# A change to a kernel

A Trainium2 kernel in Tile. Each change is traced through the code before it is run; then its result is given, and at the end why.

## The inputs

From the reference program:

~~~python
D_MODEL = 1024
BATCH = 1
SEQ = 512
DEPTH = 1
DEC_BATCH = 8
DEC_SEQ = 1
PAST_LEN = 1024
PAGE_SIZE = 128
SSM_W = D_MODEL // 2
SSM_GROUP = 16
SSM_GROUPS = SSM_W // SSM_GROUP
SSM_STATE = 64
HEAD_DIM = 64
N_HEADS = (D_MODEL - SSM_W) // HEAD_DIM
KV_HEADS = 2
Q_PER_KV = N_HEADS // KV_HEADS
NSA_W = N_HEADS * HEAD_DIM
MIX_W = SSM_W + NSA_W
KV_W = KV_HEADS * HEAD_DIM
CMP_BLOCK = 32
CMP_STRIDE = 16
CMP_HID = 2 * HEAD_DIM
SLC_BLOCK = 64
TOP_N = 16
N_LOCAL_BLOCKS = 2
WINDOW = 512
Q_BLOCK = 128
ROPE_THETA = 500000.0
ROPE_DIM = HEAD_DIM // 4
RMS_EPS = 1e-6
NEG_INF = -1e30
IN_W = 2 * SSM_W + 2 * NSA_W + 6 * KV_W + 3 * N_HEADS
IN_SPLITS = (SSM_W, 2 * SSM_W, 2 * SSM_W + NSA_W, 2 * SSM_W + 2 * NSA_W, 2 * SSM_W + 2 * NSA_W + 6 * KV_W)
kernel_name = 'hymba_s5_nsa_decode_step'
~~~

The reference program's inputs, by name, type and shape:

~~~text
x_prompt: float32 [1, 512, 1024]
x_sample: float32 [8, 1, 1024]
cache_kv: float32 [1, 80, 128, 4, 2, 64]
cache_win: float32 [1, 8, 512, 2, 2, 64]
state_ssm_re: float32 [1, 8, 32, 64]
state_ssm_im: float32 [1, 8, 32, 64]
page_table: int32 [8, 8]
norm_w: float32 [1, 1024]
w_in: float32 [1, 1024, 2840]
gate_b: float32 [1, 8, 3]
q_norm_w: float32 [1, 64]
k_norm_w: float32 [1, 3, 64]
cmp_pe: float32 [1, 2, 32, 64]
cmp_w1: float32 [1, 2, 2048, 128]
cmp_b1: float32 [1, 2, 128]
cmp_w2: float32 [1, 2, 128, 64]
ssm_lam_re: float32 [1, 32, 64]
ssm_lam_im: float32 [1, 32, 64]
ssm_log_step: float32 [1, 32]
ssm_b_re: float32 [1, 32, 64, 16]
ssm_b_im: float32 [1, 32, 64, 16]
ssm_c_re: float32 [1, 32, 16, 64]
ssm_c_im: float32 [1, 32, 16, 64]
ssm_d: float32 [1, 512]
w_glu: float32 [1, 512, 1024]
w_out: float32 [1, 1024, 1024]
~~~

## The kernel

This version passes the check below. Parts that the changes do not touch are left out, as marked.

~~~python
import math
from contextlib import ExitStack
import concourse.bass as bass
import concourse.tile as tile
from concourse import mybir
from concourse._compat import with_exitstack
F32 = mybir.dt.float32
F32R = mybir.dt.float32r
BF16 = mybir.dt.bfloat16
I32 = mybir.dt.int32
AF = mybir.ActivationFunctionType
ALU = mybir.AluOpType
AX = mybir.AxisListType
AFTER = mybir.DependencyInfo(mybir.DependencyClass.Sync, mybir.DependencyReason.DATA)
PSUM = bass.MemoryType.PSUM
# ... lines 16 to 36 left out
):
    nc = tc.nc
    G, T = nc.gpsimd, nc.tensor
# ... lines 40 to 50 left out
    V, S = PsumFirst(nc.vector), PsumFirst(nc.scalar)
# ... lines 52 to 62 left out
    def pt_(name, cols=1024, dt=F32, parts=128):
        return big.tile([parts, cols], dt, tag="P", name=nm(name), bufs=NP)
# ... lines 65 to 68 left out
    def st(shape, name, dt=F32, bufs=1, tag=None):
        n = nm(name)
        return sm.tile(shape, dt, tag=tag or n, name=n, bufs=bufs)
# ... lines 72 to 80 left out
    def pb(use):
        tag = ROUTE[use]
        return psum.tile([128, 512], F32, tag=tag, name=nm(tag), bufs=BANKS[tag])
# ... lines 84 to 87 left out
        T.matmul(out, ah, bh, start=start, stop=False, skip_group_check=True)
        T.matmul(out, al, bh, start=False, stop=False, skip_group_check=True)
        T.matmul(out, ah, bl, start=False, stop=stop, skip_group_check=True)
# ... lines 91 to 131 left out
        for _ in range(n):
# ... lines 133 to 181 left out
        tiles = []
# ... lines 183 to 224 left out
    def row_table(i):
# ... lines 226 to 230 left out
        if i % 2:
            S.copy(rsT[:, 128 * i - 128:128 * i + 128], pr[0][:, 128 * i - 128:128 * i + 128])
        return (c_,)
    xsT = st([128, 64], "xsT", tag="xsT")
    def sample_scale():
# ... lines 236 to 239 left out
        V.tensor_tensor(xsT.rearrange("p (k n) -> p k n", n=8), p[:, 0:64].rearrange("p (k n) -> p k n", n=8),
                        nwT.unsqueeze(2).to_broadcast([128, 8, 8]), op=ALU.mult)
        return (i_,)
    def sample_split():
        for kp in range(4):
            dst = h3(hTh[kp])[:, :, 512:520]
            p3 = xsT[:, 16 * kp:16 * kp + 16].rearrange("p (k n) -> p k n", n=8)
            S.copy(dst, p3)
            i_ = V.tensor_tensor(h3(hTl[kp])[:, :, 512:520], p3, dst.bitcast(F32), op=ALU.subtract)
# ... lines 249 to 263 left out
    with ExitStack() as s_:
        for i_ in tail:
            s_.enter_context(tc.issue_after(i_.ins))
        Wu.append(prep(256))
    last["x"] = last["split"]
    def chan_mm(W, evac_b, evac_a, first=False):
        A = pb("a")
        if first:
            for k in range(8):
                for c2 in range(2):
                    csl = slice(128 * c2, 128 * c2 + 128)
# ... lines 275 to 278 left out
            for k in range(8):
                for c2 in range(2):
                    csl = slice(128 * c2, 128 * c2 + 128)
# ... lines 282 to 285 left out
        for c2 in range(2):
            csl = slice(128 * c2, 128 * c2 + 128)
# ... lines 288 to 301 left out
    def u_mm(wc, W):
        ts = [k3("uT", 528) for _ in range(2)]
# ... lines 304 to 314 left out
        for c2 in range(2):
# ... lines 316 to 322 left out
            U.append(tv)
# ... lines 324 to 332 left out
    identb = st([128, 128], "identb", BF16)
    with tc.issue_after(last["x"].ins):
        V.tensor_copy(identb, ident)
    identr = st([128, 128], "identr", F32R)
    with tc.issue_after(last["x"].ins):
        V.tensor_copy(identr, ident)
    causb = st([128, 128], "causb", BF16)
    with tc.issue_after(last["x"].ins):
        V.tensor_copy(causb, cst[:, C_CAUS:C_CAUS + 128])
    cmaskb = st([128, 4, 32], "cmaskb", BF16)
    with tc.issue_after(last["x"].ins):
        V.tensor_copy(cmaskb.rearrange("p a b -> p (a b)"), cst[:, C_CMASK:C_CMASK + 128])
    kvt = [big.tile([128, 768], F32, tag="kv", name=f"kvt{i}", bufs=5) for i in range(4)]
    kvs = big.tile([8, 768], F32, tag="kv", name="kvs", bufs=5)
# ... lines 347 to 354 left out
    def put(i, c, src, copy):
        n, kv_, qk_ = rowset(i)
        if c < 2:
            copy(qk_[:, 256 * c:256 * c + 256], src[:, 0:256])
            return
        kd = c - 2
        copy(kv_[:, 256 * kd:256 * kd + 256], src[:, 0:256])
# ... lines 362 to 366 left out
    def qkv_prep(c):
        n = QKV[c][1]
        pz = pb("ph")
        def use(raw, k0, nk):
            for k in range(k0, k0 + nk):
                q = k % 4
                T.matmul(pz[32 * q:32 * q + 8, :n], xsT[:, 8 * k:8 * k + 8], raw[:, k - k0], start=(k < 4), stop=(k >= 4),
                         skip_group_check=True, tile_position=(0, 32 * q))
        W = prep(*QKV[c], use=use)
        zs = k3("zs", n, 8)
        S.copy(zs, pz[0:8, :n])
        for q in range(1, 4):
            V.tensor_tensor(zs, pz[32 * q:32 * q + 8, :n], zs, op=ALU.add)
        put(4, c, zs, S.copy)
        return W
    def qkv_mm(c, W):
        n = QKV[c][1]
        for i in range(4):
            tsl = slice(128 * i, 128 * i + 128)
# ... lines 386 to 393 left out
    with tc.issue_after(last["x"].ins):
        V.tensor_copy(lsb.rearrange("p (a n) -> p a n", n=64), ls.unsqueeze(2).to_broadcast([16, 2, 64]))
# ... lines 396 to 416 left out
    def exp_exact(out, x, n, r):
# ... lines 418 to 420 left out
        V.tensor_scalar(n, n, MAGIC, None, op0=ALU.subtract)
# ... lines 422 to 424 left out
        V.tensor_scalar(n, n, 127.0, 8388608.0, op0=ALU.add, op1=ALU.mult)
# ... lines 426 to 429 left out
        V.scalar_tensor_tensor(out, out, 1.0, pw2.bitcast(F32), op0=ALU.add, op1=ALU.mult)
    exp_exact(dt_, spT[:, 34:50], t1, t2)
    V.tensor_tensor(nr, lr, dt_, op=ALU.mult)
    V.tensor_tensor(ang, li, dt_, op=ALU.mult)
    exp_exact(mag, nr, t1, t2)
    V.tensor_scalar(t2, ang, 1.0 / (2 * pi), MAGIC, op0=ALU.mult, op1=ALU.add)
    V.tensor_scalar(t2, t2, MAGIC, None, op0=ALU.subtract)
# ... lines 437 to 442 left out
    V.tensor_scalar(ur, t1, 1536.0, None, op0=ALU.add)
    V.tensor_scalar(ur, ur, 1536.0, None, op0=ALU.subtract)
    V.tensor_tensor(ui, t1, ur, op=ALU.subtract)
# ... lines 446 to 448 left out
    S.activation(cs, t2, AF.Sin, bias=hpi, scale=-1.0)
# ... lines 450 to 454 left out
    UW = [st([128, 16, NE], "UW", bufs=2, tag="Ssl") for _ in range(2)]
    gk = lambda t: t.rearrange("p (g k) -> p g k", k=NE)
    th_, tn = k2("th", 16 * NE), k2("tn", 16 * NE)
    kb = kk8.unsqueeze(1).to_broadcast([128, 16, NE])
    V.tensor_tensor(gk(th_), ur.unsqueeze(2).to_broadcast([128, 16, NE]), kb, op=ALU.mult)
    V.tensor_scalar(tn, th_, 1.0 / (2 * pi), MAGIC, op0=ALU.mult, op1=ALU.add)
    V.tensor_scalar(tn, tn, MAGIC, None, op0=ALU.subtract)
# ... lines 462 to 464 left out
    V.tensor_tensor(gk(tn), ui.unsqueeze(2).to_broadcast([128, 16, NE]), kb, op=ALU.mult)
    V.tensor_tensor(th_, th_, tn, op=ALU.add)
# ... lines 467 to 469 left out
    S.activation(UW[0].rearrange("p g k -> p (g k)"), tn, AF.Sin, bias=hpi, scale=-1.0)
    V.tensor_tensor(ar, mag, cs, op=ALU.mult)
    V.tensor_tensor(ai, mag, sn, op=ALU.mult)
    V.tensor_tensor(den, lr, lr, op=ALU.mult)
    V.tensor_tensor(t1, li, li, op=ALU.mult)
    V.tensor_tensor(den, den, t1, op=ALU.add)
    V.reciprocal(den, den)
    V.tensor_scalar(nr, ar, 1.0, None, op0=ALU.subtract)
    V.tensor_tensor(t1, nr, lr, op=ALU.mult)
    V.tensor_tensor(t2, ai, li, op=ALU.mult)
    V.tensor_tensor(t1, t1, t2, op=ALU.add)
    V.tensor_tensor(fr, t1, den, op=ALU.mult)
    V.tensor_tensor(t1, ai, lr, op=ALU.mult)
    V.tensor_tensor(t2, nr, li, op=ALU.mult)
    V.tensor_tensor(t1, t1, t2, op=ALU.subtract)
    V.tensor_tensor(fi, t1, den, op=ALU.mult)
    def cmul(eng, orr, oi, xr, xi, yr, yi, s1, s2):
        eng.tensor_tensor(s1, xr, yr, op=ALU.mult)
        eng.tensor_tensor(s2, xi, yi, op=ALU.mult)
        eng.tensor_tensor(orr, s1, s2, op=ALU.subtract)
# ... lines 490 to 499 left out
    bc = lambda t, e, n: t[:, e:e + 1].to_broadcast([128, n, 16])
# ... lines 501 to 503 left out
    V.tensor_tensor(mag8, mag, mag, op=ALU.mult)
    V.tensor_tensor(mag8, mag8, mag8, op=ALU.mult)
    V.tensor_tensor(mag8, mag8, mag8, op=ALU.mult)
    CTr, CTi, CNi = part_of(16, 16), part_of(16, 16), st([128, 16, 16], "CNi", tag="CNi")
    for src, ct_ in ((c_re, CTr), (c_im, CTi)):
# ... lines 509 to 514 left out
        for g2 in range(2):
            S.copy(ct_[64 * g2:64 * g2 + 64], pv[:, :, g2, :])
    V.tensor_scalar(CNi, CTi, -1.0, None, op0=ALU.mult)
    br_t, bi_t = k2("br", 256), k2("bi", 256)
# ... lines 519 to 522 left out
    cmul(V, bbr, bbi, g3(br_t), g3(bi_t), fr.unsqueeze(2).to_broadcast([128, 16, 16]),
         fi.unsqueeze(2).to_broadcast([128, 16, 16]), g3(k2("bs", 256)), g3(k2("bs", 256)))
# ... lines 525 to 542 left out
    with tc.issue_after(last["x"].ins):
        V.tensor_tensor(Dm[96:128].rearrange("p (g c) -> p g c", c=16), Dm[96:128].rearrange("p (g c) -> p g c", c=16),
                        cst[96:128, C_DM:C_DM + 16].unsqueeze(1).to_broadcast([32, 32, 16]), op=ALU.mult)
    def ssm_tables(sq):
        gs = slice(4 * sq, 4 * sq + 4)
        P_ = pt_("P")
# ... lines 549 to 551 left out
        def pw4(t, e0):
            return t[:, e0:e0 + 8, gs].rearrange("p e g -> p g e").unsqueeze(3).to_broadcast([128, 4, 8, 16])
        def c4(t):
            return t[:, gs].unsqueeze(2).to_broadcast([128, 4, 8, 16])
        V.tensor_tensor(v4(pt1), pw4(pwr, 1), c4(bbr), op=ALU.mult)
        V.tensor_tensor(v4(pt2), pw4(pni, 1), c4(bbi), op=ALU.mult)
        V.tensor_tensor(Pr, pt1, pt2, op=ALU.add)
        V.tensor_tensor(v4(pt1), pw4(pwr, 1), c4(bbi), op=ALU.mult)
        V.tensor_tensor(v4(pt2), pw4(pwi, 1), c4(bbr), op=ALU.mult)
        V.tensor_tensor(Pi, pt1, pt2, op=ALU.add)
        for g2 in range(2):
            sl = slice(64 * g2, 64 * g2 + 64)
            S.copy(cb[sl, 0, :, g2, :], CTr[sl, gs])
            S.copy(cb[sl, 1, :, g2, :], CNi[sl, gs])
        WX = pt_("WX")
        for a in range(2):
# ... lines 568 to 570 left out
            S.copy(WX[:, 512 * a:512 * a + 512], p)
        p = pb("tr")
        for a in range(2):
            for gp in range(4):
                T.matmul(p[32 * gp:32 * gp + 32, 0:128], cb[:, a, gp].rearrange("p a c -> p (a c)"),
                         P_[:, 512 * a + 128 * gp:512 * a + 128 * gp + 128], start=(a == 0), stop=(a == 1),
                         skip_group_check=True, tile_position=(0, 32 * gp))
        ktt = k1("ktt")
        S.copy(ktt, p[:, 0:128])
# ... lines 580 to 583 left out
        S.copy(k3_, p[:, :128].rearrange("p (g c) -> p g c", c=16))
# ... lines 585 to 587 left out
        WY = pt_("WY")
        w1_, w2_ = k2("wt"), k2("wt")
        V.tensor_tensor(v4(w1_), pw4(pwr, 0), c4(CTr), op=ALU.mult)
        V.tensor_tensor(v4(w2_), pw4(pni, 0), c4(CTi), op=ALU.mult)
        V.tensor_tensor(WY[:, 0:512], w1_, w2_, op=ALU.add)
        V.tensor_tensor(v4(w1_), pw4(pni, 0), c4(CTr), op=ALU.mult)
        V.tensor_tensor(v4(w2_), pw4(pwr, 0), c4(CNi), op=ALU.mult)
        V.tensor_tensor(WY[:, 512:1024], w1_, w2_, op=ALU.add)
        E = k2("E").rearrange("p (a g k) -> p a g k", a=2, k=64)
        for a in range(2):
            S.copy(E[:, a, :, 0:32], UW[a][:, gs, 0:32])
        es = k2("es").rearrange("p (b a g k) -> p b a g k", b=2, a=2, k=32)
        for b in range(2):
            V.tensor_tensor(es[:, b], E[:, :, :, 0:32], UW[b][:, gs, 32:33].unsqueeze(1).to_broadcast([128, 2, 4, 32]), op=ALU.mult)
        V.tensor_tensor(E[:, 0, :, 32:64], es[:, 0, 0], es[:, 1, 1], op=ALU.subtract)
        V.tensor_tensor(E[:, 1, :, 32:64], es[:, 0, 1], es[:, 1, 0], op=ALU.add)
        return WX, WY, E
    def ssm_run(sq, tabs):
        gs = slice(4 * sq, 4 * sq + 4)
        WX, WY, E = tabs
        S.copy(coef.rearrange("p (g k) -> p g k", k=64)[:, :, 1:64], mag8[:, gs].unsqueeze(2).to_broadcast([128, 4, 63]))
        X = k2("Xc", 576).rearrange("p (a g n) -> p a g n", a=2, n=72)
        for a in range(2):
            p = pb("ac")
            for gp in range(4):
                for g2 in range(2):
                    T.matmul(p[64 * g2:64 * g2 + 64, 72 * gp:72 * gp + 72],
                             WX[:, 512 * a + 128 * gp + 64 * g2:512 * a + 128 * gp + 64 * g2 + 64],
                             U[sq][:, 2 * gp + g2, 8:80], start=(gp == 0), stop=(gp == 3), skip_group_check=True,
                             tile_position=(0, 64 * g2))
            S.copy(X[:, a], p[:, :288].rearrange("p (g n) -> p g n", n=72))
        ga = pt_("ga")
# ... lines 620 to 622 left out
        ebc = lambda a: E[:, a:a + 1].to_broadcast([128, 2, 4, 64])
        V.tensor_tensor(A, X[:, :, :, 0:64], ebc(0), op=ALU.mult)
        V.tensor_tensor(C, X[:, :, :, 0:64], ebc(1), op=ALU.mult)
        V.tensor_tensor(A[:, 0], A[:, 0], C[:, 1], op=ALU.add)
        V.tensor_tensor(A[:, 1], A[:, 1], C[:, 0], op=ALU.subtract)
        TT = pt_("TT")
# ... lines 629 to 632 left out
        V.tensor_tensor(A, B, ebc(0), op=ALU.mult)
        V.tensor_tensor(C, B, ebc(1), op=ALU.mult)
        HB = k2("HB", 584).rearrange("p (a g n) -> p a g n", a=2, n=73)
        S.copy(HB[:, :, :, 0:9], h09[:, :, :, gs].rearrange("p a b g -> p a g b"))
        for a, op in enumerate((ALU.subtract, ALU.add)):
            V.tensor_tensor(HB[:, a, :, 9:73], A[:, a], C[:, 1 - a], op=op)
        S.copy(hfin[:, :, gs], HB[:, :, :, 72])
        S.copy(hs[:, :, :, gs], X[:, :, :, 64:72].rearrange("p a g b -> p a b g"))
        ysb = ga[:, 0:576]
        py = [pb("tr"), pb("tr")]
        for gp in range(4):
            for b in range(2):
                for g2 in range(2):
                    sl = slice(64 * g2, 64 * g2 + 64)
                    for c in range(2):
                        o = 512 * b + 128 * gp + 64 * c
                        T.matmul(py[g2][64 * c:64 * c + 64, 72 * gp:72 * gp + 72], WY[sl, o:o + 64], HB[sl, b, gp, 0:72],
                                 start=(gp == 0 and b == 0), stop=False, skip_group_check=True, tile_position=(64 * g2, 64 * c))
        for gp in range(4):
            for g2 in range(2):
                for c in range(2):
                    T.matmul(py[g2][64 * c:64 * c + 64, 72 * gp:72 * gp + 72], TT[:, 512 * c + 2 * gp + g2:512 * c + 512:8],
                             U[sq][:, 2 * gp + g2, 0:72], start=False, stop=True, skip_group_check=True,
                             tile_position=(0, 64 * c))
        for g2 in range(2):
            S.copy(ysb.rearrange("p (a b n) -> p a b n", b=2, n=72)[:, :, g2, :],
# ... lines 659 to 665 left out
    def ssm_states():
        h1 = k2("h1").rearrange("p (z a b g) -> p z a b g", z=2, a=2, g=16)
        for z, t in enumerate((ar, ai)):
            V.tensor_tensor(h1[:, z], h0, t.unsqueeze(1).unsqueeze(1).to_broadcast([128, 2, 8, 16]), op=ALU.mult)
        V.tensor_tensor(hs, hs, h1[:, 0], op=ALU.add)
        V.tensor_tensor(hs[:, 0], hs[:, 0], h1[:, 1, 1], op=ALU.subtract)
        V.tensor_tensor(hs[:, 1], hs[:, 1], h1[:, 1, 0], op=ALU.add)
        p = pb("tr")
        for part in range(2):
            T.transpose(p[:16, 128 * part:128 * part + 128], hfin[:, part, :], ident)
            T.transpose(p[:, 256 + 128 * part:384 + 128 * part], hs[:, part].rearrange("p b g -> p (b g)"), ident)
# ... lines 677 to 680 left out
        for part, dp, dsm in ((0, sre_p, sre_s), (1, sim_p, sim_s)):
            nc.sync.dma_start(dp[0, 0].rearrange("(a c) n -> a (c n)", c=2), hfo[:, 128 * part:128 * part + 128])
            nc.sync.dma_start(dsm[0].rearrange("b (a c) n -> (b a) (c n)", c=2), hso[:, 128 * part:128 * part + 128])
    def norm_rope(i, keys):
        n, kv_, q_ = rowset(i)
        if keys:
            src = kv_.rearrange("p (k v n) -> p k v n", v=2, n=128)[:, :, 0, :]
            hd, h, sh = src.rearrange("p k (g d) -> p k g d", g=2), 6, (n, 3, 2)
            nw_ = nw4[:n, 1:4].unsqueeze(2).to_broadcast([n, 3, 2, 64])
            e = lambda t: t.rearrange("p (k g) d -> p k g d", g=2)
            bc = lambda t: t.unsqueeze(1).unsqueeze(1).to_broadcast([n, 3, 2, 8])
        else:
            src = q_
            hd, h, sh = src.rearrange("p (h d) -> p h d", d=64), 8, (n, 8)
            nw_ = nw4[:n, 0:1].to_broadcast([n, 8, 64])
            e = lambda t: t
            bc = lambda t: t.unsqueeze(1).to_broadcast([n, 8, 8])
        sq = k3("sq", 64 * h, n)
        S.activation(sq.rearrange("p (k n) -> p k n", n=128) if keys else sq, src, AF.Square)
        V.tensor_tensor(hd, hd, nw_, op=ALU.mult)
        rs = st([n, 14], "rsq", bufs=2, tag=f"rsq{n}")[:, 0:h]
        V.tensor_reduce(rs, sq.rearrange("p (h d) -> p h d", d=64), axis=AX.X, op=ALU.add)
# ... lines 703 to 706 left out
        rb = e(rs.unsqueeze(2)) if keys else rs.unsqueeze(2)
        V.tensor_tensor(hd, hd, rb.to_broadcast([*sh, 64]), op=ALU.mult)
# ... lines 709 to 712 left out
        V.tensor_tensor(x1, r_[0], r_[1], op=ALU.subtract)
# ... lines 714 to 724 left out
    sg = [[ht("sg"), ht("sg")] for _ in range(2)]
    sgv = lambda j, ct: sg[j][ct // 2][:, 512 * (ct % 2):512 * (ct % 2) + 512]
    sgS = [st([128, 4, 8], "sgS") for _ in range(2)]
# ... lines 728 to 732 left out
    def gate_mm(i, W):
        j, wc = i // 2, i % 2
        def evac_b(c2, B):
            V.tensor_tensor(sgv(j, 2 * wc + c2)[:, 256:512], B[:, 0:256], rsT[:, 256:512], op=ALU.mult)
            S.copy(sgS[j][:, 2 * wc + c2], B[:, 256:264])
        def evac_a(A):
            V.tensor_tensor(sg[j][wc].rearrange("p (c n) -> p c n", c=2)[:, :, 0:256], A,
                            rsT[:, 0:256].unsqueeze(1).to_broadcast([128, 2, 256]), op=ALU.mult)
        yield from chan_mm(W, evac_b, evac_a)
    def silu2(z, th):
        S.activation(th, z, AF.Tanh, scale=0.5)
        V.scalar_tensor_tensor(z, th, 1.0, z, op0=ALU.add, op1=ALU.mult)
# ... lines 745 to 758 left out
    def dense():
# ... lines 760 to 787 left out
        Wg.append(gate_prep(1))
# ... lines 789 to 791 left out
        Wg.append(gate_prep(2))
# ... lines 793 to 796 left out
        Wg.append(gate_prep(3))
        norm_rope(2, False)
        norm_rope(3, False)
        yield 1
        run(gate_mm(2, Wg[2]))
        yield 1
        run(gate_mm(3, Wg[3]))
    u_mm(0, Wu[0])
    merge((dense(), 10), (ssm_all(), 12))
    QB = st([128, 4, 2, 32], "QB", tag="CNi")
    V.memset(QB, 0.0)
    KN = st([128, 2, 8], "KN")
    p = pb("tr")
    qsv = k3("qsv", 512, 8).rearrange("p (r g d) -> p r g d", r=4, g=2)
    V.tensor_copy(qsv, qsr.rearrange("p (g r d) -> p r g d", g=2, d=64))
    for r in range(4):
        T.transpose(p[:, 8 * r:8 * r + 8], qsv[:, r].rearrange("p g d -> p (g d)"), ident[:8, :8])
    for kd in range(2):
        T.transpose(p[:, 32 + 8 * kd:40 + 8 * kd], kvs[:, 256 * (kd + 1):256 * (kd + 1) + 128], ident[:8, :8])
    qv = p[:, 0:32].rearrange("p (r a b) -> p a b r", r=4, b=2)
    for g in range(2):
        for b2 in range(2):
            V.tensor_copy(QB[64 * g:64 * g + 64, :, b2, 4 * g:4 * g + 4], qv[64 * g:64 * g + 64, :, b2, :])
# ... lines 820 to 833 stand in the diff
            S.copy(ks[:, kd, :, 0], kz)
# ... lines 835 to 842 stand in the diff
            p = pb("qk")
            for kd in range(2):
                for a in range(2):
                    T.transpose(p[:, 256 * a + 128 * kd:256 * a + 128 * kd + 128].bitcast(F32R),
                                ks[:, kd, g, a].rearrange("p e d -> p (e d)"), identr)
            for a in range(2):
                S.copy(KTv(g, a)[:, :, 128 * i:128 * i + 128],
                              p[:, 256 * a:256 * a + 256].rearrange("p (k n) -> p k n", n=128))
            yield 1
    yTh, yTl, wg = [], [], []
    mixS = st([128, 8, 8], "mixS", tag="xsT")
    def load_y():
        for q in range(4):
            raw = k2("yT", 520)
            nc.sync.dma_start(raw, scr_y[128 * q:128 * q + 128])
            if q % 2 == 0:
                yTh.append(ht("yTh", 1040, F32R))
                yTl.append(ht("yTl", 1040, F32R))
            sl = slice(520 * (q % 2), 520 * (q % 2) + 520)
            split(yTh[q // 2][:, sl], yTl[q // 2][:, sl], raw)
    def glu_prep(ct):
        raw, hi, lo = pt_("wg"), ht("wgh", 1024, F32R), ht("wgl", 1024, F32R)
        rv = raw.rearrange("p (k a n) -> p k a n", a=2, n=128)
# ... lines 866 to 870 left out
    def glu(ct, hi, lo):
        y = lambda t, k, a, n: t[k // 2][:, 520 * (k % 2) + a:520 * (k % 2) + a + n]
        nat = sgv(0, ct).rearrange("p (k t) -> p t k", t=8)
        for n, t0 in ((264, 0), (256, 4)):
            A = [None, None]
            bank = pb("glu")
            for a in (1, 0):
                if n == 264 and a == 0:
                    bank = pb("glu")
                A[a] = bank[:, 256 * a:256 * a + 256] if n == 256 else bank[:, 0:264]
                for k in range(4):
                    wsl = slice(256 * k + 128 * a, 256 * k + 128 * a + 128)
# ... lines 883 to 893 left out
    def load_w1(tile_):
        r = [[tile_("W1r") for _ in range(2)] for _ in range(2)]
# ... lines 896 to 906 left out
    def gelu2(out, pin, n, bias):
        xb, x2 = k3("gx"), k3("gx2")
        for kd in range(2):
            S.activation(xb[:, n * kd:n * kd + n], pin(kd), AF.Identity, bias=bias[:, kd:kd + 1])
        xx, yy = xb[:, :2 * n], x2[:, :2 * n]
        S.activation(yy, xx, AF.Square)
        V.tensor_scalar(yy, yy, 0.044715, 1.0, op0=ALU.mult, op1=ALU.add)
        V.tensor_tensor(yy, yy, xx, op=ALU.mult)
        S.activation(yy, yy, AF.Tanh, scale=GC)
        V.scalar_tensor_tensor(out, yy, 1.0, xx, op0=ALU.add, op1=ALU.mult)
    kcT = st([128, 2, 2, 32], "kcT", F32R)
    vbd = st([128, 2, 4, 64], "vbd", tag="Dm")
    W1h = [[None] * 2 for _ in range(2)]
    W1l = [[None] * 2 for _ in range(2)]
    def compress_prompt():
# ... lines 922 to 930 left out
        XPv = [k2("XP", 528).rearrange("p (j n) -> p j n", n=66) for _ in range(2)]
        for kd in range(2):
            V.tensor_copy(XPv[kd][:, :, 64:66], peT[:, 16 * kd:16 * kd + 16].rearrange("p (a j) -> p j a", j=8))
        ch = pt_("ch")
# ... lines 935 to 945 left out
        for kd in range(2):
            for jp in range(8):
                for a in range(2):
                    for c in range(2):
                        o = 128 * jp + 64 * c
                        T.matmul(ph[64 * c:64 * c + 64, 65 * kd:65 * kd + 65], W1r[kd][a][:, o:o + 64], XPv[kd][:, jp, a:a + 65],
                                 start=(kd == 0 and jp == 0 and a == 0), stop=(jp == 7 and a == 1), skip_group_check=True,
                                 tile_position=(0, 64 * c))
# ... lines 954 to 957 left out
        V.memset(vbd, 0.0)
        pk = pb("cmp")
        for e in range(2):
            T.matmul(pk[64 * e:64 * e + 64, 0:64], w2[:, 0, :], hidp[:, 0:64], start=True, stop=True, tile_position=(0, 64 * e))
        kcs = k1("kcs", 64)
        S.mul(kcs, pk[:, 0:64], 0.5)
        V.tensor_copy(kcT[:, :, 0, :], kcs.rearrange("p (g c) -> p g c", g=2))
        V.tensor_tensor(kcT[:, :, 1, :], kcs.rearrange("p (g c) -> p g c", g=2), kcT[:, :, 0, :].bitcast(F32), op=ALU.subtract)
        pk = pb("cmp")
        for r in range(4):
            for g in range(2):
                T.matmul(pk[32 * r:32 * r + 32, 64 * g:64 * g + 64], hidp[:, 64 + 32 * g:64 + 32 * g + 32], w2[:, 1, :],
                         start=(g == 0), stop=(g == 1), skip_group_check=True, tile_position=(0, 32 * r))
        for r in range(4):
            sl = slice(32 * r, 32 * r + 32)
            S.mul(vbd[sl, :, r, :], pk[sl, 0:128].rearrange("p (g d) -> p g d", g=2), 0.5)
        yield 1
    sg4 = [t.rearrange("p (r n) -> p r n", n=512) for t in sg[1]]
    after_qk, after_pv = [], []
    def attention(i):
        n = 128 * (i + 1)
        qsl = slice(128 * i, 128 * i + 128)
# ... lines 980 to 993 stand in the diff
        S.activation(pcs, pcs, AF.Exp)
        V.tensor_reduce(den_[:, 0, :], pcs, axis=AX.X, op=ALU.add)
        pcT = k2("pcT", 256)
        def gated(g, oT):
            hs_ = slice(4 * g, 4 * g + 4)
            cg = cf[:, hs_, :]
            V.reciprocal(den_[:, :, hs_], den_[:, :, hs_])
            V.tensor_tensor(cg, gates[:, i, :].rearrange("p (h k) -> p h k", k=3)[:, hs_], den_.rearrange("p k h -> p h k")[:, hs_],
                            op=ALU.mult)
            if i == 0:
                V.tensor_scalar(cg[:, :, 0:1], cg[:, :, 0:1], cst[:, C_OK:C_OK + 1], None, op0=ALU.mult)
            p2 = pb("p2")
            for r in range(4):
                T.transpose(p2[:, 128 * r:128 * r + 128], oT[:, 128 * r:128 * r + 128], ident)
            pcv = pb("pcv")
            T.matmul(pcv[:, 0:256], pcT[:, 128 * g:128 * g + 128], vbd[:, g].rearrange("p r d -> p (r d)"), start=True, stop=True)
            tt = k2("tt").rearrange("p (r b d) -> p r b d", b=2, d=64)
            V.tensor_tensor(tt, p2.rearrange("p (r b d) -> p r b d", b=2, d=64),
                            cg[:, :, 1:3].unsqueeze(3).to_broadcast([128, 4, 2, 64]), op=ALU.mult)
            ov = onorm.rearrange("p (r g d) -> p r g d", g=2, d=64)[:, :, g, :]
            V.tensor_tensor(ov, pcv[:, 0:256].rearrange("p (r d) -> p r d", d=64),
                            cg[:, :, 0:1].to_broadcast([128, 4, 64]), op=ALU.mult)
            G.tensor_tensor(ov, ov, tt[:, :, 0, :], op=ALU.add)
            G.tensor_tensor(ov, ov, tt[:, :, 1, :], op=ALU.add)
            if g == 1:
                after_pv.append(mixed)
        def mixed():
            p = pb("mixed")
            for r in range(4):
                T.transpose(p[:, 128 * r:128 * r + 128], onorm[:, 128 * r:128 * r + 128], ident)
            for hf in range(2):
                o = sg4[hf][:, :, qsl]
                V.scalar_tensor_tensor(o, p[:, 256 * hf:256 * hf + 256].rearrange("p (r n) -> p r n", n=128), 0.5, o,
# ... lines 1027 to 1050 stand in the diff
                else:
                    wg.append(glu_prep(0))
            if g == 0:
                p = pb("pcT")
                for g_ in range(2):
                    T.transpose(p[:, 128 * g_:128 * g_ + 128], pcs[:, 4 * g_:4 * g_ + 4].rearrange("p r c -> p (r c)"), ident)
                S.copy(pcT, p[:, 0:256])
            if after_qk:
                after_qk.pop()()
                yield 1
            po = pb("po")
            behind = []
            for kt in range(i + 2):
                if kt <= i:
                    pTs = []
                    for br in range(2):
                        p = pb("pT")
                        for r in range(4):
                            T.transpose(p[:, 128 * r:128 * r + 128], P[r][:, br, 128 * kt:128 * kt + 128], ident)
                        pT = k2("pT")
                        pTs.append((pT, S.copy(pT, p)))
                    behind.append(pTs)
                if kt:
                    with tc.high_priority():
                        for br in range(2):
                            c0 = 256 * (1 + br) + 128 + 64 * g
                            mm = T.matmul(po[64 * br:64 * br + 64, :], kvt[kt - 1][:, c0:c0 + 64], behind[kt - 1][br][0],
                                          start=(kt == 1), stop=(kt == i + 1), tile_position=(0, 64 * br))
                            if br == 0:
# ... lines 1080 to 1083 left out
            last["att"] = S.copy(oT, po)
            while after_pv:
                after_pv.pop()()
            after_qk.append(lambda g=g, oT=oT: gated(g, oT))
# ... lines 1088 to 1092 left out
    def sample_setup():
        pn = pb("cmp")
        for pr_ in range(4):
            for b2 in range(2):
                T.matmul(pn[32 * b2:32 * b2 + 32, 2 * pr_:2 * pr_ + 2], QB[:, pr_, b2, :], KN[:, :, 2 * pr_ + b2], start=True,
                         stop=True, skip_group_check=True, tile_position=(0, 32 * b2))
        V.tensor_copy(snew, pn[0:64, 0:8])
        pg = pb("cmp")
        for pr_ in range(4):
            T.matmul(pg[0:64, 24 * pr_:24 * pr_ + 24], cst[:8, C_OHBT + 64 * pr_:C_OHBT + 64 * pr_ + 64], gates[:8, 4, :],
                     start=True, stop=True, skip_group_check=True)
        grow = k1("grow", 96, 64).rearrange("p (a k h) -> p a k h", k=3, h=8)
        V.tensor_tensor(grow, pg[0:64, 0:96].rearrange("p (a h k) -> p a k h", h=8, k=3),
                        cst[:64, C_OHH:C_OHH + 8].unsqueeze(1).unsqueeze(1).to_broadcast([64, 4, 3, 8]), op=ALU.mult)
        V.tensor_reduce(gr3, grow, axis=AX.X, op=ALU.add)
# ... lines 1108 to 1112 left out
        for kd in range(2):
            for n_ in ("h", "l"):
                XT[kd, n_] = st([128, 2, 258], "XT", F32R, tag="U", bufs=4)
                with tc.issue_after(last["nr"].ins):
                    V.memset(XT[kd, n_][:, :, 256:258].bitcast(F32), 0.0)
    def gather_pair(pr_, out):
        Vs = [ht("Vs") for _ in range(2)]
        Vs = [t.rearrange("p (j n) -> p j n", n=128) for t in Vs]
        Ssl = st([128, 513], "Ssl", bufs=2, tag="Ssl")
# ... lines 1122 to 1128 left out
        def load(jq):
            pk2 = pb("gpk")
            gts[jq] = []
            for b2 in range(2):
                gt_ = ld("kvg")
                G.indirect_dma_start(out=gt_, out_offset=None, in_=ckv,
                                     in_offset=bass.IndirectOffsetOnAxis(ap=idx[:, 2 * pr_ + b2, jq:jq + 1], axis=0))
# ... lines 1136 to 1143 left out
                gts[jq].append(xr_)
            kT = k2("kT")
            kTs.append((kT, (S.copy if jq % 2 else V.tensor_copy)(kT, pk2)))
        def transposed(jq, kd):
# ... lines 1148 to 1154 left out
            S.copy(xh[:, :, 0:256], p3)
            V.tensor_tensor(xl[:, :, 0:256], p3, xh[:, :, 0:256].bitcast(F32), op=ALU.subtract)
        def scores(jq):
            pS1 = pb("gs")
            with tc.high_priority():
                for j in range(2):
                    for b2 in range(2):
                        o = 64 * j + 32 * b2
                        mm = T.matmul(pS1[o:o + 32, 0:256], QB[:, pr_, b2, :], kTs[jq - 1 + j][0][:, 256 * b2:256 * b2 + 256],
                                      start=True, stop=True, skip_group_check=True, tile_position=(0, o))
# ... lines 1165 to 1167 left out
        def products(jq, kd):
            xh, xl = XT[kd, "h"], XT[kd, "l"]
            for part in range(3):
                for e in range(2):
                    wsl = slice(128 * (4 * e + jq), 128 * (4 * e + jq) + 128)
                    for a in range(2):
                        T.matmul(ph3[:, kd], (W1l if part == 1 else W1h)[kd][a][:, wsl], (xl if part == 2 else xh)[:, e, a:a + 256],
                                 start=(jq == 0 and kd == 0 and part == 0 and e == 0 and a == 0),
                                 stop=(jq == 3 and part == 2 and e == 1 and a == 1), skip_group_check=True)
                if part:
# ... lines 1178 to 1193 left out
    def window_scores(pr_, out):
# ... lines 1195 to 1199 left out
        Swn = st([128, 257], "Swn", bufs=1, tag="h0")
        kTs = []
        for b2 in range(2):
# ... lines 1203 to 1206 left out
            S.copy(kT, p)
            kTs.append(kT)
        pw = pb("win")
        for a in range(2):
            for b2 in range(2):
                o = 64 * a + 32 * b2
                T.matmul(pw[o:o + 32, 0:256], QB[:, pr_, b2, :], kTs[b2][:, 256 * a:256 * a + 256], start=True, stop=True,
                         skip_group_check=True, tile_position=(0, o))
# ... lines 1215 to 1220 left out
    def finish_pair(pr_, gat, win):
        (Vs, Ssl, hid), (Swn, wv) = gat, win
        rmx = st([64, 3], "rmx", bufs=2, tag="rmx")
        rden = st([64, 3], "rden", bufs=2, tag="rden")
        pk = pb("fin")
        for g in range(2):
            T.matmul(pk[64 * g:64 * g + 64, 0:128], w2[:, 0, :], hid[:, 128 * g:128 * g + 128], start=True, stop=True,
                     tile_position=(0, 64 * g))
# ... lines 1229 to 1232 left out
        for b2 in range(2):
            T.matmul(pk[32 * b2:32 * b2 + 32, 0:63], QB[:, pr_, b2, :], kc[:, 64 * b2:64 * b2 + 63], start=True, stop=True,
                     skip_group_check=True, tile_position=(0, 32 * b2))
        V.tensor_reduce(rmx[:, 0:1], pk[0:64, 0:63], axis=AX.X, op=ALU.max, negate=True)
        Scm = k1("Scm", 64, 64)
        V.memset(Scm[:, 63:64], 0.0)
        S.activation(Scm[:, 0:63], pk[0:64, 0:63], AF.Exp, bias=rmx[:, 0:1], accum_out=rden[:, 0:1])
        yield 1
        pk = pb("fin")
        for g in range(2):
            T.matmul(pk[:, 64 * g:64 * g + 64], hid[:, 256 + 128 * g:256 + 128 * g + 128], w2[:, 1, :],
                     start=(g == 0), stop=(g == 1), skip_group_check=True)
# ... lines 1245 to 1252 left out
        rc0 = st([64, 1], "rc0", bufs=2, tag="rc0")
        V.reciprocal(rc0, rden[:, 0:1])
        V.tensor_scalar(pcn, Scm, rc0, None, op0=ALU.mult)
        pi_ = pb("fin")
        for a in range(2):
            T.matmul(pi_[64 * a:64 * a + 64, 0:64], cst[:64, C_GRP:C_GRP + 64], pcn, start=True, stop=True,
                     skip_group_check=True, tile_position=(0, 64 * a))
        pim = k1("pim", 64)
        S.copy(pim, pi_[:, 0:64])
# ... lines 1262 to 1265 left out
        V.tensor_reduce(imp, pim.rearrange("p (b j) -> p b j", j=4), axis=AX.X, op=ALU.add)
        V.tensor_tensor(imp[:, 1:16], imp[:, 1:16], pim.rearrange("p (b j) -> p b j", j=4)[:, 0:15, 3], op=ALU.add)
        V.tensor_reduce(mn[:, 0:1], imp[:, 1:15], axis=AX.X, op=ALU.min)
# ... lines 1269 to 1271 left out
        V.tensor_reduce(mn[:, 1:2], tie, axis=AX.X, op=ALU.max)
# ... lines 1273 to 1275 left out
        V.tensor_tensor(s4, s4, tie.unsqueeze(1).unsqueeze(3).to_broadcast([128, 4, 16, 8]), op=ALU.add)
        nmx, sm_ = [st([128, 2], "nmx", bufs=4, tag="nmx") for _ in range(2)]
        V.tensor_reduce(nmx[:, 0:1], Ssl, axis=AX.X, op=ALU.max, negate=True)
        V.tensor_reduce(nmx[:, 1:2], Swn, axis=AX.X, op=ALU.max, negate=True)
# ... lines 1280 to 1282 left out
        S.activation(Ssl, Ssl, AF.Exp, bias=nmx[:, 0:1], accum_out=sm_[:, 0:1])
        S.activation(Swn, Swn, AF.Exp, bias=nmx[:, 1:2], accum_out=sm_[:, 1:2])
        V.tensor_copy(rden[:, 1:3], sm_[64:128])
        V.tensor_tensor(rden[:, 1:3], rden[:, 1:3], sm_[0:64], op=ALU.add)
        en = st([64, 2], "en", bufs=2, tag="en")
        V.tensor_copy(en[:, 0:1], Ssl[0:64, 512:513])
        V.tensor_copy(en[:, 1:2], Swn[0:64, 256:257])
        rc = st([64, 3], "rc", bufs=2, tag="rc")
# ... lines 1291 to 1294 left out
        V.tensor_tensor(pnw_, cst[:64, C_OHB + 8 * pr_:C_OHB + 8 * pr_ + 8].unsqueeze(1).to_broadcast([64, 2, 8]),
                        en.unsqueeze(2).to_broadcast([64, 2, 8]), op=ALU.mult)
# ... lines 1297 to 1307 left out
        S.copy(pT0, p)
# ... lines 1309 to 1315 left out
        S.copy(pT1[:, 0:320], p[:, 0:320])
# ... lines 1317 to 1319 left out
        todo = [[] for _ in range(4)]
        for b2 in range(2):
            for j in range(8):
                o = 128 * (2 * (j // 4) + j % 2) + 64 * (j // 2 % 2) + 32 * b2
                todo[2 * b2 + j % 2].append((pT0[:, o:o + 32], Vs[b2][:, j]))
            for r in range(4):
                o = 128 * (r % 2) + 64 * (r // 2) + 32 * b2
                todo[2 * b2 + r % 2].append((pT1[:, o:o + 32], wv[:, b2, r]))
            todo[2 * b2].append((pT1[:, 256 + 32 * b2:288 + 32 * b2], vc))
            for kd in range(2):
                c0, o = 384 + 256 * kd, 320 + 64 * kd + 32 * b2
                todo[2 * b2 + 1].append((pT1[0:8, o:o + 32], kvs[:, c0:c0 + 128]))
        for j in range(8):
            for q in range(4):
                if j < len(todo[q]):
                    T.matmul(pO[32 * q:32 * q + 32, 0:128], todo[q][j][0], todo[q][j][1], start=(j == 0), stop=(j == len(todo[q]) - 1),
                             skip_group_check=True, tile_position=(0, 32 * q))
        Osb = k1("Osb")
        S.copy(Osb, pO[:, 0:128])
# ... lines 1339 to 1341 left out
        for g in range(2):
            sl = slice(64 * g, 64 * g + 64)
            bs = slice(2 * pr_, 2 * pr_ + 2)
# ... lines 1345 to 1354 left out
    ys = pt_("ys", 1024, F32, 8)
    def wo_load(q):
        W = [None] * 2
        for half in (1, 0):
            raw = pt_("wo") if q < 2 else ld("wo")
# ... lines 1360 to 1364 left out
    def wo_sample(q, W):
        pz = pb("ph")
        for half in range(2):
            raw = W[half][2]
            for k4 in range(4):
                T.matmul(pz[32 * k4:32 * k4 + 8, 0:256], mixS[:, 4 * half + k4], raw[:, 256 * k4:256 * k4 + 256], start=(half == 0),
                         stop=(half == 1), skip_group_check=True, tile_position=(0, 32 * k4))
# ... lines 1372 to 1374 left out
    def wo_mm(q, W, i2):
        sl = slice(256 * q, 256 * q + 256)
        parts = 2 if (q, i2) == (3, 1) else 1
        n = 2 // parts
        for h in range(parts):
            i0 = 2 * i2 + h
            rows = slice(128 * i0, 128 * (i0 + n))
            acc = pb("wo")[:, 0:256 * n]
            xr = k2("xr", 256 * n).rearrange("p (i n) -> p i n", i=n)
            nc.sync.dma_start(xr, x_prompt[0, rows, sl].rearrange("(i p) n -> p i n", p=128))
            for b in range(n):
                i = i0 + b
                for kn, k in enumerate((4, 5, 6, 7, 0, 1, 2, 3)):
                    msl = slice(512 * (k % 2) + 128 * i, 512 * (k % 2) + 128 * i + 128)
                    wsl = slice(256 * (k % 4), 256 * (k % 4) + 256)
# ... lines 1390 to 1392 left out
            nc.sync.dma_start(y_prompt[0, rows, sl].rearrange("(i p) n -> p i n", p=128), xr)
# ... lines 1394 to 1406 left out
    gat, win = [[] for _ in range(4)], [[] for _ in range(4)]
    def sample_pair(pr_):
        g = gather_pair(pr_, gat[pr_])
        f = finish_pair(pr_ - 1, gat[pr_ - 1], win[pr_ - 1]) if pr_ else iter(())
        for i_, _ in enumerate(g):
# ... lines 1412 to 1417 left out
    def prompt():
# ... lines 1419 to 1429 left out
        for i in range(4):
            if i < 3:
                wg.append(glu_prep(i + 1))
# ... lines 1433 to 1451 left out
    for q in range(4):
        wo_sample(q, W[q])
        if q < 2:
            W.append(wo_load(q + 2))
# ... lines 1456 to 1499 left out
def kernel(**inputs):
# ... lines 1501 to 1507 left out
    for name, a in [(n, inputs[n]) for n in _INS] + [("constants", _constants())]:
        a = _np.ascontiguousarray(a)
        arrays[f"in_{name}_dram"] = a
        args.append(nc.dram_tensor(f"in_{name}_dram", a.shape, _mybir.dt.from_np(a.dtype), kind="ExternalInput").ap())
    for i, (shape, dtype) in enumerate(_OUTS):
        dt = _mybir.dt.from_np(_np.dtype(dtype))
        args.append(nc.dram_tensor(f"out_{i}_dram", shape, dt, kind="ExternalOutput").ap())
# ... lines 1515 to 1518 left out
~~~

## The check

Each version is built for the chip and then run in the instruction-level simulator with its race detector on. The run must end, and the outputs must be finite and agree with the reference within bounds. A version can fail by a data race, a semaphore race, a deadlock, NaN or inf, wrong values, a read of memory that it has not written, or a refusal by the build. The simulator fills memory that was never written with NaN and refuses most reads of bytes that still belong to an earlier tile. Tile gives a tile its slot at its first write; tiles of one tag take their slots in the order in which the code first writes them, while other ready work may be reordered; a deadlock over slots is found when the kernel is built. The race detector takes semaphore waits and drains, with what follows from them, as order. Queue order serves between TensorE's matmuls and transposes, except in the row-tile case below; on another engine it does not order a compute instruction's write after an earlier compute instruction's read, whatever the distance. It also counts as data races, when nothing orders them, two engines on one PSUM bank and 32-partition quadrant, reads included; two matmuls from different row tiles of one tiling mode into one bank and quadrant; and two Pool instructions in which different Q7 cores both read or both write the same 16 partitions, the cores being counted from each operand's start partition. A wait on an engine's compute instruction covers its earlier compute instructions. Most reads of SBUF or PSUM bytes last written under another tensor's name are refused, padding included.

## Change 1, to the kernel above

~~~diff
--- before.py
+++ after.py
@@ -820,14 +820,13 @@
     V.tensor_copy(KN.rearrange("p k b -> p (k b)"), p[:, 32:48])
     QT = [[ht("QT", 1024, F32R) for _ in range(2)] for _ in range(2)]
     KT = [[ht("KT", 1024, F32R) for _ in range(2)] for _ in range(2)]
-    QTv = lambda g, r: QT[g][r // 2][:, 512 * (r % 2):512 * (r % 2) + 512]
+    QTv = lambda g, r, a: QT[g][a][64 * (r % 2):64 * (r % 2) + 64, 512 * (r // 2):512 * (r // 2) + 512]
     KTv = lambda g, a: KT[g][a].rearrange("p (k n) -> p k n", k=2)
     def qk_tile(i):
         _, kv_, q_ = rowset(i)
-        qs = pt_("qs", 1024, F32R).rearrange("p (h a d) -> p h a d", a=2, d=64)
-        qh = q_.rearrange("p (h d) -> p h d", d=64)
-        S.copy(qs[:, :, 0, :], qh)
-        V.tensor_tensor(qs[:, :, 1, :], qh, qs[:, :, 0, :].bitcast(F32), op=ALU.subtract)
+        qs = pt_("qs", 1024, F32R)
+        S.copy(qs[:, 0:512], q_)
+        V.tensor_tensor(qs[:, 512:1024], q_, qs[:, 0:512].bitcast(F32), op=ALU.subtract)
         ks = pt_("ks", 1024, F32R).rearrange("p (k g a e d) -> p k g a e d", k=2, g=2, a=2, d=64)
         for kd in range(2):
             kz = kv_[:, 256 * kd + 256:256 * kd + 384].rearrange("p (g d) -> p g d", g=2).unsqueeze(2).to_broadcast([128, 2, 2, 64])
@@ -835,8 +834,10 @@
             V.tensor_tensor(ks[:, kd, :, 1], kz, ks[:, kd, :, 0].bitcast(F32), op=ALU.subtract)
         for g in range(2):
             p = pb("qk")
-            for r in range(4):
-                T.transpose(p[:, 128 * r:128 * r + 128].bitcast(F32R), qs[:, 4 * g + r].rearrange("p a d -> p (a d)"), identr)
+            for a in range(2):
+                for h in range(2):
+                    o = 512 * a + 256 * g + 128 * h
+                    T.transpose(p[:, 256 * a + 128 * h:256 * a + 128 * h + 128].bitcast(F32R), qs[:, o:o + 128], identr)
             for hf in range(2):
                 S.copy(QT[g][hf].rearrange("p (h n) -> p h n", n=512)[:, :, 128 * i:128 * i + 128],
                        p[:, 256 * hf:256 * hf + 256].rearrange("p (h n) -> p h n", n=128))
@@ -980,14 +981,20 @@
         den_ = st([128, 3, 8], "den", bufs=2, tag="den")
         cf = st([128, 8, 3], "cf", bufs=2, tag="cf")
         onorm = k2("onorm")
-        pc = pb("pc")
-        pc4 = pc.rearrange("p (h a c) -> p h a c", a=2, c=32)
-        for h in range(8):
-            T.matmul(pc4[:, h], QTv(h // 4, h % 4)[:, qsl], kcT[:, h // 4], start=(h == 0), stop=False, skip_group_check=True)
-        T.matmul(pc4[:, :, 0], identb, cmaskb[:, i:i + 1, :].to_broadcast([128, 8, 32]), start=False, stop=True,
-                 skip_group_check=True)
+        pc = [pb("pc").rearrange("p (h n) -> p h n", n=64)[:, 0:4] for _ in range(2)]
         pcs = k2("pcs", 256).rearrange("p (h c) -> p h c", c=32)
-        V.tensor_reduce(pcs, pc.rearrange("p (h a c) -> p h c a", a=2, c=32), axis=AX.X, op=ALU.add)
+        for h in range(0, 8, 2):
+            for a in range(2):
+                for e in range(2):
+                    rows = slice(64 * e, 64 * e + 64)
+                    T.matmul(pc[e][:, h // 2, 0:(32 if a else 64)], QTv(h // 4, h % 4 + e, a)[:, qsl],
+                             kcT[rows, h // 4, 0] if a else kcT[rows, h // 4].rearrange("p a c -> p (a c)"), start=(h == 0 and a == 0),
+                             stop=False, skip_group_check=True, tile_position=(64 * e, 0))
+        for e in range(2):
+            T.matmul(pc[e][:, :, 0:32], identb, cmaskb[:, i:i + 1, :].to_broadcast([128, 4, 32]), start=False, stop=True,
+                     skip_group_check=True)
+            V.tensor_reduce(pcs.rearrange("p (h e) c -> p e h c", e=2)[:, e], pc[e].rearrange("p h (a c) -> p h c a", a=2), axis=AX.X,
+                            op=ALU.add)
         mxc = st([128, 8], "mxc", bufs=2, tag="mxc")
         V.tensor_reduce(mxc, pcs, axis=AX.X, op=ALU.max)
         V.tensor_tensor(pcs, pcs, mxc.unsqueeze(2).to_broadcast([128, 8, 32]), op=ALU.subtract)
@@ -1027,24 +1034,31 @@
                                        op0=ALU.mult, op1=ALU.mult)
         for g in range(2):
             P = []
-            for r in range(4):
-                mx = st([128, 2], "mx", bufs=4, tag="mx")
-                pS = []
+            for h in range(2):
+                mx = [st([128, 2], "mx", bufs=4, tag="mx") for _ in range(2)]
+                prv = [pt_("P").rearrange("p (b n) -> p b n", b=2) for _ in range(2)]
                 for brs in ([slice(0, 2)] if n <= 256 else [slice(0, 1), slice(1, 2)]):
                     m = brs.stop - brs.start
-                    bank = pb("S").rearrange("p (b n) -> p b n", b=m)[:, :, :n]
-                    for a in range(2):
-                        T.matmul(bank, QTv(g, r)[:, qsl], KTv(g, a)[:, brs, :n], start=(a == 0), stop=False, skip_group_check=True)
-                    T.matmul(bank[:, :, n - 128:n], identb, causb.unsqueeze(1).to_broadcast([128, m, 128]), start=False, stop=True,
-                             skip_group_check=True)
-                    pS += [bank[:, b] for b in range(m)]
-                    V.tensor_reduce(mx[:, brs], bank, axis=AX.X, op=ALU.max, negate=True)
-                prv = pt_("P").rearrange("p (b n) -> p b n", b=2)
-                for br in range(2):
-                    S.activation(prv[:, br, :n], pS[br], AF.Exp, bias=mx[:, br:br + 1],
-                                 accum_out=den_[:, 1 + br, 4 * g + r:4 * g + r + 1])
-                P.append(prv)
-                yield 1
+                    banks = [pb("S").rearrange("p (b n) -> p b n", b=m)[:, :, :n] for _ in range(2)]
+                    with tc.high_priority():
+                        for part in range(3):
+                            for e in range(2):
+                                T.matmul(banks[e], QTv(g, 2 * h + e, int(part == 1))[:, qsl],
+                                         KTv(g, int(part == 2))[64 * e:64 * e + 64, brs, :n], start=(part == 0), stop=False,
+                                         skip_group_check=True, tile_position=(64 * e, 0))
+                    for e in range(2):
+                        T.matmul(banks[e][:, :, n - 128:n], identb, causb.unsqueeze(1).to_broadcast([128, m, 128]), start=False,
+                                 stop=True, skip_group_check=True)
+                    for e in range(2):
+                        V.tensor_reduce(mx[e][:, brs], banks[e], axis=AX.X, op=ALU.max, negate=True)
+                        for br in range(brs.start, brs.stop):
+                            o = 4 * g + 2 * h + e
+                            S.activation(prv[e][:, br, :n], banks[e][:, br - brs.start], AF.Exp, bias=mx[e][:, br:br + 1],
+                                         accum_out=den_[:, 1 + br, o:o + 1])
+                    yield 1
+                if n <= 256:
+                    yield 1
+                P += prv
             if i == 3:
                 if g == 0:
                     load_y()
~~~

### Trace

1. Hunks in order.
- Hunk 1: `QTv` gains `a` and picks `QT[g][a]`, partitions `64*(r%2)` to +64, columns `512*(r//2)` to +512. `qs` (tag "P") becomes flat, hi in columns 0:512 and lo in 512:1024.
- Hunk 2: the four q transposes into `pb("qk")` take `qs[:, o:o+128]`, with `o = 512a + 256g + 128h`.
- Hunk 3: `pc` becomes two `pb("pc")` tiles of view [128, 4, 64]. There are sixteen K=64 row-tiled matmuls, two mask matmuls and two reduces into `pcs`.
- Hunk 4: heads go in pairs, with two "mx" tiles, two "P" tiles and two `pb("S")` tiles per `brs`. Three-part row-tiled matmuls sit under `high_priority`. Exp moves inside the `brs` loop and the yields move.

2. Is `qs` fully written? `S.copy(qs[:, 0:512], q_)` writes the first half and the subtract writes 512:1024, both under the same name. The old view `p (h d)` with 8 heads of 64 makes `q_` 512 wide, so all 1024 columns are covered before any transpose.

3. Transposes. For g=0, (a,h) gives o = 0, 128, 512, 640. For g=1 it gives 256, 384, 768, 896, and the last slice ends at 1024. Columns `256g+128h` to +128 hold heads 4g+2h and 4g+2h+1. After the transpose, partitions 0-63 carry the even head's d and 64-127 the odd head's. Outputs land at p columns 0, 128, 256, 384, filling the bank once.

4. The kept copy moves `p[:, 256*hf:256*hf+256]` to `QT[g][hf]` viewed (h n) with n=512. So hf now equals a, and column block h holds pair h. `QTv(g, r, a)` reads `QT[g][a]`, partition half r%2, block r//2, which is head 4g + 2(r//2) + r%2 = 4g+r. Writer and reader agree.

5. Are the K operands valid on both partition halves? `kz` is broadcast over e into `ks[:, kd, :, 0]` and `ks[:, kd, :, 1]`, and the transpose input is `(e d)`. `KTv(g, a)` therefore holds the same key part on 0-63 and on 64-127, with a=0 hi and a=1 lo. `kcT` comes from `pk[64e:64e+64]` computed with identical operands for e=0,1, so it is duplicated as well. Slicing rows `64e` gives the right key.

6. Compressed scores, by hand.
- h=0, a=0: `pc[e][:, 0, 0:64]` = q_hi(head e) times `kcT[rows, 0]` as (hi 32 columns, lo 32 columns).
- h=0, a=1: columns 0:32 gain q_lo times k_hi.
- h=4: g=1, r=e, slot 2. h=6: g=1, r=2+e, slot 3, columns 192:256.
Slot j of `pc[e]` is head 2j+e. The reduce writes `pcs` viewed `p e h c` at [:, e], index h*2+e, so the two reduces together fill all eight heads. The sum over a gives hh + lh + hl + mask. The dropped lo·lo term is second order, the product of two residuals.

7. Written-bits in `pc[e]`. The Trainium skill, "PSUM — Partial Sum Buffer", states that a first matmul clears the bits of the whole bank on the quadrants it writes, and that later matmuls overwrite where a bit is clear and add where it is set. `start=(h == 0 and a == 0)` fires once per tile with M=128, so all four quadrants are cleared. At h=2, a=0, columns 64:128 are clear and get overwritten, and a=1 adds on 64:96. The mask matmul adds on columns 0:32 of each slot, all set. The reduce reads columns 0:256, all written by the a=0 matmuls.

8. Row tiles in one bank? In hunk 3, e=0 uses tile (0,0) into `pc[0]` and e=1 uses tile (64,0) into `pc[1]`. They are two live tiles, hence two banks, and each bank sees a single 64-row tile. Hunk 4 has the same pairing through `banks[e]`. The mask matmul into `pc[1]` or `banks[1]` is the full 128-row array, a different tiling mode, which the check's conflict rule (row tiles "of one tiling mode") does not count. The Trainium skill, "TensorE: Matmul & The Clock Gate", states that matmuls start and end in program order. When a slot passes from an e=0 tile to an e=1 tile, the new first write waits for the release, which depends on the V or S reader, which itself waited on the old matmuls.

9. Tile positions. The same TensorE page requires the row position to equal the operands' start partition and the column position the output's. Both operands start at 64e and the outputs start at partition 0, which fits `(64*e, 0)`. Whether float32r operands are accepted with a 64-row tile is not settled: the Trainium skill does not say, and the printed row-tiled matmuls in `ssm_run` use F32 tiles. Moving sizes are 64 or 32 in hunk 3. In hunk 4 they are m·n = 256 (i=0), 512 (i=1), 384 (i=2) and 512 (i=3), all even and within one bank.

10. Main scores. part 0 is q_hi·k_hi with start, part 1 is q_lo·k_hi, part 2 is q_hi·k_lo. For i=0, `banks[e]` is [128, 2, 128] at columns 0:128 and 256:384, all written at part 0, and the causal add covers n-128:n = 0:128. For i=3, m=1 and `br - brs.start` = 0 for both trips. `o = 4g+2h+e` runs over 0..7 and br over 0,1, so `den_[:, 1:3]` is filled. `P += prv` orders P as r = 2h+e, matching `P[r]` in the later transposes, which read columns below 128(i+1) = n.

11. Two engines on a bank. The reduce on `banks[e]` writes `mx[e][:, brs]`, which each Exp on that bank takes as bias. ScalarE therefore follows VectorE by data, and VectorE follows the mask matmul.

12. Slots for "S". Before, at n>256, both banks of `pS` were first written before the Exp lines, so two were held in code order. Now also two are live, and both are released by Exp before the next `brs`. The old yield came after all readers, and the new `yield 1` also follows both Exp groups, so no S bank is held across a yield.

13. Slots for "P" and "mx". All four `prv` stay live until the transposes, as before. With n>256, `prv[0]` and `prv[1]` are first written at br=0, and an interleaved "P" tile may be written between br=0 and br=1. The peak is unchanged. The release of `banks[1]` waits on the slot of `prv[1]`, whose previous owner is earlier in tag order. "mx" needs two live tiles of four.

14. Slots for "pc". Two tiles are now written in turn: `pc[0]` is first written at h=0, e=0, `pc[1]` next, and the release of `pc[0]` needs its later matmuls. For both to be live together there must be at least two buffers on the routed tag. `ROUTE` and `BANKS` stand in left-out lines. No yield lies between these writes and the two reduces, so no other stream's work is traced between them.

15. Weighing. Indices, written-bits, coverage and bank pairing close in steps 2 to 11. Two points stay open on unprinted matter: the buffer count behind "pc" and float32r with row tiles (a refusal). Neither is shown by the printed lines. The riskiest new access is the pair of row-tiled writes into PSUM, closed by `banks = [pb("S")... for _ in range(2)]` and the matching list for `pc`. The forecast is a pass.

Verdict before the run: it passes the check (chance of passing: 66 in 100).

### Result

The version passed the check.

## Why change 1 passed

A near version failed with a data race:

~~~text
PsumBankConflict: PSUM bank conflict (core 0): PE WRITE(a470_3262) and the earlier PE WRITE(a470_3262) both use PSUM bank 5, partitions 0-31, and nothing orders them: the earlier instruction is PE instruction #1755 and engine PE is only synchronized with PE instructions through #1726. PSUM collision: two Tensor Engine matmuls from different row tiles (stationary operands at SBUF partitions 0 and 64, tiling mode 64x128) write the same PSUM bank quadrant (partitions 0-127 and 0-127) without ordering. The PE array runs different row tiles of one tiling mode concurrently; on trn2 this is NRT error 1004 (PSUM_COLLISION) at 4 or more fp32 columns per matmul and silently wrong sums at 1-2 columns.
[cut]
~~~

From that version to this one:

~~~diff
--- before.py
+++ after.py
@@ -982,17 +982,18 @@
         cf = st([128, 8, 3], "cf", bufs=2, tag="cf")
         onorm = k2("onorm")
-        pc = pb("pc")
-        pc4 = pc.rearrange("p (h a c) -> p h a c", a=2, c=32)
+        pc = [pb("pc").rearrange("p (h n) -> p h n", n=64)[:, 0:4] for _ in range(2)]
+        pcs = k2("pcs", 256).rearrange("p (h c) -> p h c", c=32)
         for h in range(0, 8, 2):
             for a in range(2):
                 for e in range(2):
-                    g, r, rows = h // 4, h % 4 + e, slice(64 * e, 64 * e + 64)
-                    T.matmul(pc4[:, h + e] if a == 0 else pc4[:, h + e, 0], QTv(g, r, a)[:, qsl],
-                             kcT[rows, g] if a == 0 else kcT[rows, g, 0], start=(h == 0 and a == 0 and e == 0), stop=False,
-                             skip_group_check=True, tile_position=(64 * e, 0))
-        T.matmul(pc4[:, :, 0], identb, cmaskb[:, i:i + 1, :].to_broadcast([128, 8, 32]), start=False, stop=True,
-                 skip_group_check=True)
-        pcs = k2("pcs", 256).rearrange("p (h c) -> p h c", c=32)
-        V.tensor_reduce(pcs, pc.rearrange("p (h a c) -> p h c a", a=2, c=32), axis=AX.X, op=ALU.add)
+                    rows = slice(64 * e, 64 * e + 64)
+                    T.matmul(pc[e][:, h // 2, 0:(32 if a else 64)], QTv(h // 4, h % 4 + e, a)[:, qsl],
+                             kcT[rows, h // 4, 0] if a else kcT[rows, h // 4].rearrange("p a c -> p (a c)"), start=(h == 0 and a == 0),
+                             stop=False, skip_group_check=True, tile_position=(64 * e, 0))
+        for e in range(2):
+            T.matmul(pc[e][:, :, 0:32], identb, cmaskb[:, i:i + 1, :].to_broadcast([128, 4, 32]), start=False, stop=True,
+                     skip_group_check=True)
+            V.tensor_reduce(pcs.rearrange("p (h e) c -> p e h c", e=2)[:, e], pc[e].rearrange("p h (a c) -> p h c a", a=2), axis=AX.X,
+                            op=ALU.add)
         mxc = st([128, 8], "mxc", bufs=2, tag="mxc")
         V.tensor_reduce(mxc, pcs, axis=AX.X, op=ALU.max)
~~~

The riskiest place is the compressed-score loop in `attention`, where K=64 matmuls alternate between `tile_position=(64 * e, 0)` for e=0 and e=1. The deciding rule appears in the message and in the Trainium skill, "PSUM — Partial Sum Buffer", and the two agree: different row tiles may not write one bank at the same time, and queue order does not separate them.

The near version had one tile, `pc = pb("pc")`, and sent both halves into it through `pc4[:, h + e]`. The message reports stationary operands at partitions 0 and 64, tiling mode 64x128, both writing bank 5. It quotes no source line, but the diff changes only this block and the changed version passed, so these matmuls are the pair.

The line that keeps this version right is `pc = [pb("pc").rearrange("p (h n) -> p h n", n=64)[:, 0:4] for _ in range(2)]`, with outputs to `pc[e]`. Each row tile owns a live tile and therefore a bank. With two banks, `start=(h == 0 and a == 0)` drops its `e == 0` term and clears each bank once. The row-tiled matmuls in the unchanged `ssm_run` were protected the same way, by `py = [pb("tr"), pb("tr")]` indexed with `g2`.

The pass is a simulator result; a chip run of either version: not run.

The trace in hindsight. Step 8 decided it, pairing each row tile with its own live tile, which is the line the near version lacked. Step 2 rested on an inferred width of `q_`, step 5 on the printed `kcT` writes, and steps 12 to 14 on left-out lines (`ROUTE`, `BANKS`, `NP`). The pass settles two points for the build and the simulator: the tag behind `pb("pc")` brings no slot deadlock, and float32r operands with a 64-row tile are accepted. It also shows that the full-array mask matmul following the row-tiled ones into the same bank is not flagged.

To carry over. When a change splits matmuls into row tiles with `tile_position=(64 * e, 0)`, check at every such loop that each row tile writes its own live PSUM tile (or that a wait or an explicit drain orders them), that each tile gets its own `start`, and that the tag has slots for all of them where they are to be live together.
